# A change to a kernel

A Trainium2 kernel in raw Bass. Each change is traced through the code before it is run; then its result is given, and at the end why.

## The inputs

From the reference program:

~~~python
D_MODEL = 1024
BATCH = 1
SEQ = 512
DEPTH = 2
HEAD_DIM = 64
ATTN_W = D_MODEL // 2
N_Q_HEADS = ATTN_W // HEAD_DIM
N_KV_HEADS = N_Q_HEADS // 4
GQA_GROUP = N_Q_HEADS // N_KV_HEADS
KV_W = N_KV_HEADS * HEAD_DIM
CONV_W = D_MODEL // 4
CONV_HEADS = CONV_W // HEAD_DIM
CONV_K = 3
FFT_W = D_MODEL // 4
FFT_GROUP_DIM = 64
FFT_GROUPS = FFT_W // FFT_GROUP_DIM
MIX_W = ATTN_W + CONV_W + FFT_W
IN_SIZES = (ATTN_W, KV_W, KV_W, ATTN_W, CONV_W, CONV_W, CONV_W, CONV_W, FFT_W, FFT_W)
IN_W = sum(IN_SIZES)
GRID_W = 64
ROPE_THETA = 10000.0
ROPE_HALF = HEAD_DIM // 2
Q_BLOCK = 128
RMS_EPS = 1e-6
LN_EPS = 1e-5
DEEPNORM_ALPHA = (2 * DEPTH) ** 0.25
DEEPNORM_BETA = (8 * DEPTH) ** -0.25
ADA_SCALE = 0.1
N_EVEN = (DEPTH + 1) // 2
N_ODD = DEPTH // 2
D_FF = 2816
FFN_RES = 0.5
NORM_EPS = 1e-6
CHUNK = 64
CONV_W_2 = 4
GLA_HEADS = 4
GLA_DK = 64
GLA_DV = 128
GLA_LORA = 16
GLA_GATE_NORM = 16.0
GLA_QK = GLA_HEADS * GLA_DK
GLA_V = GLA_HEADS * GLA_DV
GDN_HEADS = 4
GDN_DK = 128
def setup_inputs(seed=0):
    out = dict(first_inputs(seed))
    for name, value in second_inputs(seed + 1).items():
        if name != "x":
            out[name + "_2"] = value
    return out
def setup_inputs(seed=0):
    import zlib
    import numpy as np
    out = dict(_drawn_inputs(seed))
    spreads = {}
    factors = {'b_ada': 4.133,
     'q_gain': 8.0,
     'k_gain': 8.0,
     'rwkv_a0_2': 3.509,
     'rwkv_k_k_2': 12.143,
     'rwkv_ln_w_2': 2.96,
     'rwkv_ln_b_2': 6.693,
     'lru_ba_2': 64.0,
     'lru_bx_2': 45.066,
     'lru_conv_b_2': 3.206}
    for name, (base, spread) in spreads.items():
        noise = np.random.default_rng([zlib.crc32(name.encode()), seed]).standard_normal(out[name].shape)
        drawn = base * np.exp(spread * noise) if base else spread * noise
        out[name] = __import__('jax').numpy.asarray(drawn.astype(out[name].dtype))
    for name, factor in factors.items():
        out[name] = (out[name] * factor).astype(out[name].dtype)
    return out
~~~

## The kernel

This version passes the check below. Parts that the changes do not touch are left out, as marked.

~~~python
from contextlib import ExitStack
import numpy as np
import concourse.bass as bass
from concourse import mybir
F32 = mybir.dt.float32
F32R = mybir.dt.float32r
ALU = mybir.AluOpType
ACT = mybir.ActivationFunctionType
AX_X = mybir.AxisListType.X
P = 128
D = 1024
T = 512
# ... lines 13 to 24 left out
LEAD = 3
# ... lines 26 to 28 left out
GA0, GC0, GF0, K0, Q0, V0, FU0, N_FIRST = 0, 4, 6, 8, 9, 13, 20, 22
CU, CC, CB = (14, 17), (15, 18), (16, 19)
ROPED = (K0, Q0, Q0 + 1, Q0 + 2, Q0 + 3)
# ... lines 32 to 39 left out
             **{U_DV + h: (8 + h, DV + h) for h in range(4)}}
U_SOLVE, U_STATE = 22, 25
GLR_ROW, DA_ROW, DB_ROW = 0, 32, 64
LX0, R0, RK0, RV0, WA0, GL0, N_ODD = 0, 0, 4, 8, 12, 13, 22
U_WA, U_K, U_V, U_GL, U_R, U_LY = 4, 5, 9, 13, 14, 18
SHIFTED = {U_WA: WA0, U_GL: GL0, **{U_K + j: RK0 + j for j in range(4)}, **{U_R + j: R0 + j for j in range(4)},
           **{U_V + j: RV0 + j for j in range(4)}}
STREAM = []
for _l in range(DEPTH):
    STREAM += [(f"first{_l}", N_FIRST, "k"), (f"firstout{_l}", KT, "k")]
for _i in range(DEPTH):
    for _j in range(2):
        for _q, _half in enumerate(HALVES):
            STREAM += [(f"ffn{_i}{_j}{_q}", 2 * _half, "k"), (f"down{_i}{_j}{_q}", 2 * KT, f"d{_q}")]
        if _j == 0:
            STREAM += [(f"mix{_i}", (N_EVEN, N_ODD)[_i % 2], "k"), (f"mixout{_i}", KT, "k")]
UNIT0, _n = {}, 0
for _name, _count, _kind in STREAM:
    UNIT0[_name] = _n
    _n += _count
N_UNITS = _n
IN_ARRAY, _m = {}, {"k": 0, "d0": 0, "d1": 0}
WIDTH = {"k": UNIT, "d0": HALVES[0] // 2 * P, "d1": HALVES[1] // 2 * P}
UNIT_WIDTH = []
for _name, _count, _kind in STREAM:
    IN_ARRAY[_name] = _m[_kind]
    _m[_kind] += _count
    UNIT_WIDTH += [WIDTH[_kind]] * _count
VECS = [("c", 8), ("bada", 48), ("qg", 2), ("kg", 2), ("cw", 12), ("lng", 16), ("lnb", 16),
        ("nw", 96), ("lorab", 2), ("glan", 1), ("gdnconv", 48), ("alog", 4), ("dtb", 4), ("gdnn", 1),
        ("mu", 14), ("w0", 4), ("a0", 4), ("kk", 4), ("ka", 4), ("rk", 4), ("lnw", 4), ("lnbb", 4),
        ("lconv", 16), ("lconvb", 4), ("lba", 4), ("lbx", 4), ("lam", 4),
        ("eps6", 1), ("eps6x4", 1), ("eps5", 1), ("epsg", 1), ("one", 1)]
VCOL, _n = {}, 0
for _name, _count in VECS:
    VCOL[_name] = _n
    _n += _count
# ... lines 77 to 83 stand in the diff
    _n += _count
NC = _n
SMALLS = [("fmix", 2 * 2 * P), ("lora", 2 * P), ("wa2", 4 * P), ("g2", 4 * P), ("lwa", 4 * P), ("lwx", 4 * P)]
SCOL, _n = {}, 0
for _name, _count in SMALLS:
    SCOL[_name] = _n
    _n += _count
NS = _n
def step_counter(name, sem, known, seen):
    count = [0]
    def signal(step=None):
        count[0] += 1
        if step is not None:
            assert (name, step) not in seen, step
            seen[name, step] = count[0]
        return sem, 1
    def so_far():
        return sem, count[0]
    def done(*step):
        return sem, known.get((name, step if len(step) > 1 else step[0]), 1)
    return signal, so_far, done
def write_program(nc, known, x_in, w_k, w_d0, w_d1, w_shift, w_ada, c_in, vec_in, cst_in, small_in, dft_in, out):
    with ExitStack() as ctx:
        def sb(name, shape, dt=F32):
            return ctx.enter_context(nc.sbuf_tensor(name, shape, dt))
        def sem(name):
            return ctx.enter_context(nc.semaphore(name))
        X = sb("residual", [P, KT, T])
        with nc.sbuf_tensor("work", [P, 48, T], F32) as BIG:
            pass
        HID = sb("hidden", [P, 24, T], F32R)
        sb("outputs", [P, 8, T])
        H = sb("normed", [P, 2 * KT, T], F32R)
        RING = sb("ring", [P, SLOTS, UNIT])
        WH = sb("weights_high", [P, SPLIT, UNIT], F32R)
        WL = sb("weights_low", [P, SPLIT, UNIT], F32R)
        CST = sb("constants", [P, NC])
        VEC = sb("vectors", [P, NV])
        SMALL = sb("small_weights", [P, NS])
        GATE = sb("silu_gate", [P, 4, T])
        RSTD = sb("rstd", [P, 2, T])
        MOD = sb("modulation", [P, 2, 24])
        SHIFT = sb("bias_offset", [P, 2 + KT])
        STAT = sb("softmax_stats", [P, 4, 32])
        LRUV = sb("lru_vectors", [P, 16])
        STATE = sb("state", [P, 4 * P])
        NORM = sb("norm_columns", [P, 12])
        PS = [ctx.enter_context(nc.psum_tensor(f"bank{i}", [P, T], F32)) for i in range(8)]
        w_loaded = [sem(f"w_loaded{i}") for i in range(SLOTS)]
        unit_high = sem("unit_high")
        unit_split = sem("unit_split")
        unit_used = sem("unit_used")
        vectors_in = sem("vectors_in")
        start_in = sem("start_in")
        x_loaded = [sem(f"x_loaded{i}") for i in range(4)]
        shift_in = [sem(f"shift_in{i}") for i in range(4)]
        c_copies_in = sem("c_copies_in")
        c_again_in = sem("c_again_in")
        scale_in = [sem(f"scale_in{u}") for u in range(KT)]
        ada_in = [sem(f"ada_in{i}") for i in range(8)]
# ... lines 144 to 149 stand in the diff
        act_signal, act_so_far, act_done = step_counter("act", sem("act_steps"), known, seen)
        dve_signal, dve_so_far, dve_done = step_counter("dve", sem("dve_steps"), known, seen)
        pool_signal, pool_so_far, pool_done = step_counter("pool", sem("pool_steps"), known, seen)
        def v(name, j=0):
            return VEC[:, VCOL[name] + j:VCOL[name] + j + 1]
        def cst(name, a=0, b=None):
            c, n = CCOL[name]
            return CST[:, c + a:c + (n if b is None else b)]
        def tile(i):
            return BIG[:, i, :]
        def by_tt(ap):
            return ap.rearrange("p (t c) -> p t c", t=TT)
        def by_chunk(ap):
            return ap.rearrange("p (n c) -> p n c", c=CH)
        def mask4(name):
            return cst(name).unsqueeze(1).broadcast_to([P, TT, P])
        def mask_chunks(name):
            return cst(name + "c").unsqueeze(1).broadcast_to([P, 4, CH])
        def compact(norm):
            return norm[0] in ("post", "pln") or norm == ("ln", 1) or norm[0] == "pre" and norm[1].startswith("mix")
        def col(tt, w=P):
            return slice(tt * w, tt * w + w)
        def loaded(u):
            return w_loaded[u % SLOTS], 16 * (u // SLOTS + 1)
        COUNT = {name: count for name, count, _ in STREAM}
        COPIED, n_copied = {}, 0
        for name, count, _ in STREAM:
            if name.startswith(("first", "mix")):
                COPIED[name] = n_copied
                n_copied += count
        def dense_bank(name, j):
            if name.startswith("firstout"):
                return PS[(1, 2, 3, 4, 5, 0)[j % 6]]
            if name == "mixout1":
                return PS[1 + j % 6]
            if name.startswith("first"):
# ... lines 186 to 193 left out
        def raw(j):
            return (cst("cos"), cst("sin"))[j % 2]
        def cumulated(j):
            return (tile(12), tile(23), tile(22), cst("sel"))[j]
        def gelu_input(i):
            return (raw(U_LY), raw(U_LY + 1), cst("sel"), tile(12))[i]
# ... lines 200 to 206 left out
        for q, half in enumerate(HALVES):
            FFN_GROUPS += [("pair", q, p, w) for p in range(half) for w in range(2)]
# ... lines 209 to 233 left out
        def ada_chunk(m):
            first = 0 if SCALE1 + 4 <= m < GATE1 else 24
            return BIG[:, first + 2 * (m % 4):first + 2 + 2 * (m % 4), :]
# ... lines 237 to 246 left out
        GSQ = [tile(25), tile(26), tile(27), cst("sel")]
        def gla_state(j, c):
            return tile(28 + 2 * j + (c - 1) // 4)[:, col((c - 1) % 4)]
        GC_ROWS, FADE = [cst("cos"), cst("sin")], [cst("sel"), STATE[:]]
        LOWER, SCORE, STATE_KEPT = [tile(28), tile(29)], [tile(30), tile(31)], tile(27)
        DXS, DXT = [tile(25), tile(26)], [cst("cos"), cst("sin")]
        DNT, DNXS = [tile(9), tile(10)], [cst("sel"), STATE[:]]
# ... lines 254 to 267 left out
        Z = [tile(40), tile(41), cst("sin"), cst("sel")]
# ... lines 269 to 327 left out
        def _(pool):
# ... lines 329 to 343 left out
            def dft_load(l):
                pool.wait_ge(tile_copied, COPIED[f"first{l}"] + N_FIRST)
# ... lines 346 to 362 left out
        def _(pe):
            def mm(o, lhsT, rhs, start=True, stop=True):
                return pe.matmul(o, lhsT, rhs, start=start, stop=stop, skip_group_check=True)
            def step(ins, *name):
                ins.then_inc(*pe_signal(name if len(name) > 1 else name[0]))
# ... lines 368 to 467 left out
                    step(ins, "meanspread", norm)
                    spread(norm)
                    stay_busy(PS[5], T, T // 2)
                else:
                    pe.wait_ge(*act_done("sq", norm, 6))
                    token_columns(PS[7], tile(6), True)
                    pe.wait_ge(*dve_done("qsum", norm))
                    token_columns(PS[7], tile(0), False)
                    pe.wait_ge(*dve_done("rsum", norm))
                    step(token_columns(PS[5], tile(17), True, True), "offset", norm)
                    step(mm(PS[6][:], cst("onesD"), tile(17)), "mean", norm)
                    pe.wait_ge(*act_done("sq", norm, KT - 1))
                    step(token_columns(PS[7], tile(7), False, True), "ms", norm)
                    spread(norm)
                    stay_busy(PS[5], *([T] * 4 if norm == ("pln", DEPTH - 1) else [T // 2]))
            def token_major(name, t0, n, bank):
                for t in range(n):
                    pe.wait_ge(tile_copied, COPIED[name] + t0 + t + 1)
                    for tt in range(TT):
                        ins = pe.transpose(PS[bank + t][:, col(tt)], tile(t0 + t)[:, col(tt)], cst("ident"))
                    step(ins, "turn", name, t)
            def first_block(l):
                name = f"first{l}"
                u0, c0 = UNIT0[name], COPIED[name]
                def part(j, a, b):
                    o, wh, wl = dense_bank(name, j)[:], WH[:, (u0 + j) % SPLIT, :], WL[:, (u0 + j) % SPLIT, :]
                    if a == 0:
                        pe.wait_ge(unit_split, u0 + j + 1)
                        if j >= FILLING + 2:
                            pe.wait_ge(tile_copied, c0 + j - 1)
                        elif FILLING > j >= 4:
                            pe.wait_ge(tile_copied, c0 + j - 3)
                    for k in range(a, b):
                        ins = product(o, wh[:, col(k)], wl[:, col(k)], H[:, k, :], H[:, KT + k, :], k == 0, k == KT - 1)
                    if b == KT:
                        ins.then_inc(unit_used, 1)
# ... lines 504 to 514 stand in the diff
                if l == 0:
                    pe.wait_ge(consts_in, 32)
                for j in range(K0 + 1, FILLING):
                    part(j, 0, 4)
                    if j - K0 - 1 < 5:
                        rms(j - K0 - 1)
# ... lines 521 to 528 stand in the diff
                        part(FILLING + at // KT, at % KT, at % KT + 1)
                def scores(p):
                    t, qt = p // 4, p % 4
                    pe.wait_ge(*dve_done("rope", l, t + 1))
                    if p == 0:
                        pe.wait_ge(*act_done("turn", name, 0))
                    if p >= 2:
                        pe.wait_ge(*act_done("exp", l, p - 2, 1))
                    if p >= 6 and p % 4 == 2:
                        pe.wait_ge(*dve_done("yattn", l, t - 1))
                    for s in range(2):
                        r = slice(64 * s, 64 * s + 64)
                        ins = mm(PS[2 * (p % 2) + s][:], tile(Q0 + t)[r, col(qt)], tile(K0)[r, :])
                    step(ins, "score", l, p)
                def turn(p, s):
                    pe.wait_ge(*dve_done("probs", l, p, s))
                    if p:
                        pe.wait_ge(*act_done("pT", l, p - 1, s))
                    else:
                        pe.wait_ge(tile_copied, c0 + FILLING)
                    for st in range(TT):
                        ins = pe.transpose(PS[4 + s][:, col(st)], probs(p, s)[:, col(st)], cst("ident"))
                    step(ins, "turned", l, p, s)
                def values(t):
                    pe.wait_ge(*act_done("pT", l, 4 * t + 3, 1))
                    if t < 3:
                        pe.wait_ge(*act_done("exp", l, 4 * t + 4, 0))
                    for st in range(TT):
                        for s in range(2):
                            ins = mm(PS[0][64 * s:64 * s + 64, :], tile(V0)[:, st * P + 64 * s:st * P + 64 * s + 64],
                                     tile(24 + 4 * s + st), start=(st == 0), stop=(st == TT - 1))
                    step(ins, "attn", l, t)
                def fourier_mix():
                    pe.wait_ge(tile_copied, c0 + FU0 + 1)
                    fm = SMALL[:, SCOL["fmix"] + l * 2 * P:SCOL["fmix"] + (l + 1) * 2 * P]
                    mm(PS[6][:, 0:2 * P], cst("c64"), fm)
                    step(mm(PS[6][:, 2 * P:4 * P], cst("s64"), fm), "fmix", l)
# ... lines 566 to 641 left out
            def ffn(f):
# ... lines 643 to 652 left out
                for q, half in enumerate(HALVES):
                    u0 = UNIT0[f"ffn{f}{q}"]
                    first = 0
                    if q == 0:
# ... lines 657 to 661 left out
                        first = LEAD
                    for j in range(first, 2 * half):
# ... lines 664 to 670 left out
                    u0, n = UNIT0[f"down{f}{q}"], half // 2
                    for t in range(KT - 2 if q == 1 else KT):
                        bank_free("down", q, t)
                        for part in range(2):
# ... lines 675 to 677 left out
                            for k in range(n):
# ... lines 679 to 681 left out
                                ins = product(o, wh[:, col(k)], wl[:, col(k)], HID[:, x, :], HID[:, 12 + x, :],
                                              x == 0, x == half - 1)
# ... lines 684 to 720 left out
            def last_tiles(f):
# ... lines 722 to 734 left out
                if f == LAST:
                    products(6, 0, 0)
                    step(products(6, 1, 0), "half", f, 6, 0)
                    products(7, 0, 0)
                    step(products(7, 1, 0), "half", f, 7, 0)
                    products(6, 0, 1)
                    mean_square(f, 0)
                    step(products(6, 1, 1), "half", f, 6, 1)
                    spread_half(f, 0)
                    products(7, 0, 1)
                    step(products(7, 1, 1), "half", f, 7, 1)
# ... lines 746 to 748 left out
                else:
                    products(6, 0, 0)
                    products(6, 0, 1).then_inc(unit_used, 1)
                    step(products(6, 1, 0), "half", f, 6, 0)
                    products(7, 0, 0)
                    step(products(7, 1, 0), "half", f, 7, 0)
# ... lines 755 to 759 left out
            def last_mix_tiles(f, banks_copied):
# ... lines 761 to 772 left out
                step(products(6, 0, 0, KT), "half", f, 6, 0)
                step(products(7, 0, 0, KT), "half", f, 7, 0)
# ... lines 775 to 779 left out
            def even_mixer():
# ... lines 781 to 799 left out
                def decay_inputs():
                    pe.wait_ge(*act_done("gate", 1))
                    pick = cst("ident", DA_ROW, DA_ROW + 64).rearrange("p (w x) -> p w x", w=2)[:, :, 0:4]
                    for tt in range(TT):
                        ins = mm(PS[7][:, 8 * tt:8 * tt + 8].rearrange("p (w h) -> p w h", w=2), tile(SM)[:, col(tt)], pick)
                    step(ins, "small")
                def decay_sums():
# ... lines 807 to 809 left out
                    mm(PS[7][:, 16:32], cst("blk1"), small(C_G))
                    for r in range(2):
                        ins = mm(PS[7][:, 32 + 16 * r:48 + 16 * r],
                                 cst("blk1", CH * r, CH * r + 1).broadcast_to([P, P]), small(C_G))
# ... lines 814 to 889 left out
                def decay_rows(g):
                    pe.wait_ge(*act_done("glasq", g))
                    pe.wait_ge(*dve_done("gcrows", g))
                    mm(PS[3 + g][:], cst("blk1"), GC_ROWS[g], stop=False)
# ... lines 894 to 1113 left out
            def odd_projection():
# ... lines 1115 to 1148 left out
                def key_squares():
                    pe.wait_ge(*act_done("rgate", 2))
                    for j in range(4):
                        pe.wait_ge(*act_done("kksq", j))
                        ins = mm(PS[6][32 * j:32 * j + 32, :], cst("blk1")[:, 32:96:2], tile(22 + j))
                    step(ins, "kk2")
                def key_roots(j):
# ... lines 1156 to 1158 left out
                    step(mm(PS[6 + j % 2][:], cst("pick")[:, col(j)], tile(22)), "kroot", j)
                def bonus(j):
                    pe.wait_ge(*dve_done("bonus0", j))
                    step(mm(PS[4 + j][:], cst("blk1"), GATE[:, j, :]), "bonus", j)
# ... lines 1163 to 1191 left out
            def rwkv():
# ... lines 1193 to 1311 left out
                def group_norm(tt, stage):
                    if stage == 0:
# ... lines 1314 to 1316 left out
                        step(mm(PS[0].rearrange("p (j c) -> p j c", j=4), cst("blk64"), BIG[:, 0:4, col(tt)]), "gmean", tt)
                    elif stage == 1:
                        pe.wait_ge(*act_done("gsq", tt))
                        for j in range(4):
                            ins = mm(PS[0][32 * j:32 * j + 32, 0:P], cst("blk64")[:, 32:96:2], tile(22)[:, col(j)])
                        step(ins, "gvar", tt)
                    elif stage == 2:
                        pe.wait_ge(*dve_done("grstd", tt))
                        for j in range(4):
                            ins = mm(PS[0][:, col(j)], cst("pick")[:, col(j)], tile(12)[:, 0:P])
# ... lines 1327 to 1356 left out
                for half in range(2):
                    a, b = 2 * half, 2 * half + 1
                    to_sum(a)
                    to_sum(b)
                    for level in range(1, LEVELS):
                        c = level - 1
                        together = half == 1 and c < 4
# ... lines 1364 to 1423 left out
        def _(act):
# ... lines 1425 to 1480 left out
            def junction(f):
# ... lines 1482 to 1484 left out
                def squared(t, h):
# ... lines 1486 to 1489 left out
                    else:
                        act.wait_ge(*pe_done("half", f, t, 0))
# ... lines 1492 to 1536 left out
                    if name.startswith("firstout"):
                        l = int(name[8])
                        if j == 4:
                            act.wait_ge(*pe_done("mean4", ("pln", l)))
                            a(tile(18), PS[6][:], ACT.Copy, "mean4", ("pln", l), scale=2.0, chain=False)
                            shifted_squares(0, l)
                            shifted_squares(1, l)
                        elif j == 5:
                            for k in (2, 3, 4):
                                shifted_squares(k, l)
                        elif j == 6:
                            shifted_squares(5, l)
                            shifted_squares(6, l)
                        elif j == 7:
                            root_table()
            def square_of_output(norm, k, source):
                if k == 0:
                    a(GATE[:, 2, :], source, ACT.Square, "osq", norm, 0, chain=False)
                else:
                    if k >= 3:
                        act.wait_ge(*dve_done("total", norm, k - 2))
                    a(GATE[:, k % 2, :], source, ACT.Square, "osq", norm, k, chain=False)
            def pre_norm(name, w, after):
                for k in range(KT):
                    act.wait_ge(*after(k))
                    a(H[:, k, :], X[:, k, :], ACT.Copy, "t", name, k, scale=v("nw", w * 8 + k), chain=False)
                    a(tile(k), X[:, k, :], ACT.Square, "sq", name, k, chain=False)
            def turned(name, t0, n, bank):
                for t in range(n):
                    act.wait_ge(*pe_done("turn", name, t))
                    a(tile(t0 + t), PS[bank + t][:], ACT.Copy, "turn", name, t, chain=False)
            def first_block(l):
                name = f"first{l}"
                u0, c0 = UNIT0[name], COPIED[name]
                def evict(j, func):
                    act.wait_ge(unit_used, u0 + j + 1)
                    if K0 <= j < V0:
# ... lines 1574 to 1583 stand in the diff
                        a(tile(17 + i), PS[6][:], ACT.Sqrt, "rsd", l, i, bias=v("eps6"), chain=False)
                    elif j == V0:
                        turned(name, V0, 1, 1)
                def turned_probs(p, s):
                    act.wait_ge(*pe_done("turned", l, p, s))
                    if p % 4 == 0 and p:
                        act.wait_ge(*pe_done("attn", l, p // 4 - 1))
                    a(BIG[:, 24 + 4 * s:28 + 4 * s, col(p % 4)], by_tt(PS[4 + s][:]), ACT.Copy, "pT", l, p, s, chain=False)
                def ft(tt):
                    act.wait_ge(*pe_done("ft", l, tt))
                    a(tile(TURNED_BY_FT[tt]), PS[6 + tt][:], ACT.Copy, "ft", l, tt, chain=False)
                def high_of_output(k):
                    act.wait_ge(*(dve_done("yattn", l, k) if k < 4 else dve_done("conv", l, k - 4) if k < 6 else
                                  dve_done("four", l, k - 6)))
                    a(H[:, k, :], tile(Y_FIRST[k]), ACT.Copy, "t", f"firstout{l}", k, chain=False)
                for p in range(PAIRS + 1):
                    if p % 2 == 0 and 2 <= p <= 12:
                        if p == 2:
                            act.wait_ge(*dve_done("rope", l, 4))
                        evict(FILLING + p // 2 - 1, ACT.Copy)
                    if p == 12:
                        act.wait_ge(*dve_done("conv", l, 1))
                        act.wait_ge(*pe_done("fmix", l))
                        a(GATE[:, 2, :], PS[6][:], ACT.Copy, "fmix", l, chain=False)
                    for s in range(2):
                        if p < PAIRS:
                            act.wait_ge(*dve_done("negmax", l, p, s))
                            if p >= 2:
                                act.wait_ge(*pe_done("turned", l, p - 2, s))
                            w = 2 * p + s
                            a(probs(p, s), PS[2 * (p % 2) + s][:], ACT.Exp, "exp", l, p, s, bias=STAT[:, 1, w:w + 1],
                              scale=0.125, accum=STAT[:, 2, w:w + 1], chain=False)
                    for s in range(2):
                        if p:
                            turned_probs(p - 1, s)
                        if p == 13:
                            ft(s)
# ... lines 1621 to 1627 left out
            def ffn(f):
                for q, half in enumerate(HALVES):
# ... lines 1630 to 1634 left out
                    for p in range(half):
# ... lines 1636 to 1928 left out
            def rwkv():
# ... lines 1930 to 1949 left out
                for half in range(2):
                    for level in range(1, LEVELS):
                        if half == 1 and level in (3, 5):
                            output(level // 2 - 1)
                        for tt in (2 * half, 2 * half + 1):
                            act.wait_ge(*(dve_done("xs", tt, level) if level < LEVELS - 1 else pe_done("xt", tt, level)))
                            a(XT[tt % 2], PS[2 * (tt % 2) + 1][:], ACT.Copy, "xt", tt, level, chain=False)
                    for tt in (2 * half, 2 * half + 1):
# ... lines 1958 to 2000 left out
            for l in range(DEPTH):
# ... lines 2002 to 2014 left out
                for k in range(KT):
                    act.wait_ge(*dve_done("t", f"first{l}", k))
                    a(H[:, k, :], tile(8 + k), ACT.Identity, "t", f"first{l}", k, bias=MOD[:, l, k:k + 1], chain=False)
# ... lines 2018 to 2022 left out
            for i in range(DEPTH):
                if i == 0:
                    pre_norm("00", 0, lambda k: dve_done("x", "first", 1, k))
# ... lines 2026 to 2040 left out
        def _(dve):
            ve = nc.vector
            def d(ins, *name, chain=True, pair=False):
                ins.then_inc(*dve_signal((name if len(name) > 1 else name[0]) if name else None))
                steps, value = dve_so_far()
                if pair:
                    dve.wait_ge(steps, value - 1)
                elif chain:
                    dve.wait_ge(steps, value)
# ... lines 2050 to 2076 left out
            def normed_input(l, after):
                for k in range(KT + 1):
                    if k < KT:
                        d(stt(tile(8 + k), tile(8 + k), MOD[:, l, 8 + k:9 + k], PS[7][:] if l else RSTD[:, 1, :], ALU.mult, ALU.mult),
                          "t", f"first{l}", k, chain=False)
                    if k:
                        dve.wait_ge(*act_done("t", f"first{l}", k - 1))
                        d(stt(H[:, KT + k - 1, :], tile(7 + k), MOD[:, l, k - 1:k], H[:, k - 1, :].bitcast(F32),
                              ALU.add, ALU.subtract), "h", f"first{l}", k - 1, chain=False)
# ... lines 2086 to 2152 left out
            def last_norm(l):
                for k in range(KT + 2):
# ... lines 2155 to 2158 left out
                    if 0 < k <= KT:
                        dve.wait_ge(*dve_done("xn", ("pln", l), k - 1))
                        d(ve.tensor_scalar(X[:, k - 1, :], X[:, k - 1, :], v("lnb", 8 * l + k - 1), None, ALU.add),
                          "x", "first", l, k - 1, chain=False)
# ... lines 2163 to 2200 left out
            def downed_half(f, t, h):
                if h and f != LAST:
                    dve.wait_ge(unit_used, last_used(f, t))
                else:
                    dve.wait_ge(*pe_done("half", f, t, h))
# ... lines 2206 to 2253 left out
                        reciprocal_half(f, 1)
                low_half(KT - 2, 0)
                low_half(KT - 1, 0)
                scaled(0, 1)
                scaled(1, 1)
                low(u + 3)
                for k in range(2, KT):
                    scaled(k, 1)
                    low_half(k - 2, 1)
                low_half(KT - 2, 1)
                low_half(KT - 1, 1)
            def ada(q, u):
                l, part = divmod(q, 3)
                m = (q - 2) * KT + u
                if q == 1:
                    dve.wait_ge(scale_in[u], 16)
                else:
                    dve.wait_ge(ada_signal(m), 16 * (1 if SCALE1 + 4 <= m < GATE1 else m // 4 + (m < GATE1)))
                w = scale_chunk(u) if q == 1 else ada_chunk((q - 2) * KT + u)
                d(ve.scalar_tensor_tensor(out=w, in0=w, scalar=v("one"), in1=BIG[:, 22:24, :], op0=ALU.mult, op1=ALU.mult,
                                          accum_out=MOD[:, l, 8 * part + u:8 * part + u + 1]), "ada", q - 1, u,
                  chain=(u == KT - 1))
                if u == KT - 1:
                    m = MOD[:, l, 8 * part:8 * part + 8]
                    d(stt(m, m, 1.0 if part else 0.0, VEC[:, VCOL["bada"] + 8 * q:VCOL["bada"] + 8 * q + 8], ALU.add, ALU.add),
                      chain=(q == 1))
            def shift():
                dve.wait_ge(*pe_done("mod", 1))
                d(ve.tensor_tensor(MOD[:, 0, 0:8], PS[7][:, 0:8], VEC[:, VCOL["bada"]:VCOL["bada"] + 8], ALU.add), "shift0",
                  chain=False)
            def first_block(l):
                name = f"first{l}"
                u0, c0 = UNIT0[name], COPIED[name]
                def normed(i):
                    dve.wait_ge(*act_done("rsd", l, i))
                    r, x = tile(17 + i), tile(ROPED[i])
# ... lines 2290 to 2298 stand in the diff
                    low(u0 + j + SPLIT)
                    if l == 0:
                        if j == K0 + 1:
                            dve.wait_ge(consts_in, 32)
                        for m in range(2 * j, 2 * j + 2) if j < KT else ():
                            ada(2 + m // KT, m % KT)
                    elif j < KT:
                        ada(2 + GATE1 // KT, j)
                    if K0 <= j < V0:
                        dve.wait_ge(tile_copied, c0 + j + 1)
                        normed(j - K0)
                    if 2 <= j - K0 < 7:
                        roped(j - K0 - 2)
                def largest(p, s):
                    w = 2 * p + s
                    d(ve.reduce_max(STAT[:, 0, w:w + 1], PS[2 * (p % 2) + s][:], AX_X))
                    d(ve.tensor_scalar(STAT[:, 1, w:w + 1], STAT[:, 0, w:w + 1], -0.125, None, ALU.mult),
                      "negmax", l, p, s, chain=False)
                def scaled_probs(p, s):
                    w = 2 * p + s
                    dve.wait_ge(*act_done("exp", l, p, s))
                    d(ve.reciprocal(STAT[:, 3, w:w + 1], STAT[:, 2, w:w + 1]))
                    d(ve.tensor_scalar(probs(p, s), probs(p, s), STAT[:, 3, w:w + 1], None, ALU.mult), "probs", l, p, s)
                def gated(t):
                    dve.wait_ge(*pe_done("attn", l, t))
                    d(ve.tensor_tensor(tile(Q0 + t), PS[0][:], tile(GA0 + t), ALU.mult), "yattn", l, t, chain=False)
                def conv(j, part):
                    u, y, w = GATE[:, 3, :], tile(CU[j]), 6 * l + j
                    if part == 0:
                        dve.wait_ge(tile_copied, c0 + CB[j] + 1)
                        d(ve.tensor_tensor(u, tile(CC[j]), tile(CU[j]), ALU.mult))
                        d(ve.tensor_scalar(y, u, v("cw", w + 2), None, ALU.mult))
                    elif part == 1:
                        d(stt(y[:, 1:T], u[:, 0:T - 1], v("cw", w), y[:, 1:T], ALU.mult, ALU.add))
                        d(stt(y[:, 0:T - 1], u[:, 1:T], v("cw", w + 4), y[:, 0:T - 1], ALU.mult, ALU.add))
                    else:
# ... lines 2335 to 2426 left out
            def ffn(f):
# ... lines 2428 to 2431 left out
                for q, half in enumerate(HALVES):
                    up, down = UNIT0[f"ffn{f}{q}"], UNIT0[f"down{f}{q}"]
                    for p in range(half):
# ... lines 2435 to 2859 left out
            def rwkv():
# ... lines 2861 to 2928 left out
                for half in range(2):
                    a, b = 2 * half, 2 * half + 1
                    start_inverse(a)
                    start_inverse(b)
                    for level in range(1, LEVELS):
                        c = level - 1
                        together = half == 1 and c < 4
# ... lines 2936 to 2994 left out
                for stage in range(4):
                    group_norm(3, stage)
            dve.wait_ge(vectors_in, 16)
            first_norm()
            bias_mean()
            low(LEAD)
            first_block(0)
            residual(0)
            following_norm(1)
            first_block(1)
            residual(1)
            last_norm(1)
            for i in range(DEPTH):
                pre_norm(f"{i}0", 6 * i, UNIT0[f"ffn{i}00"])
                ffn(f"{i}0")
                junction(f"{i}0")
                pre_norm(f"mix{i}", 6 * i + 2, UNIT0[f"mix{i}"])
                if i % 2 == 0:
                    even_mixer()
                else:
                    odd_projection()
                    rwkv()
                for k in range(KT - 2):
                    dve.wait_ge(tile_copied, COPIED[f"mixout{i}"] + k + 1)
                    total_of_output(f"mix{i}", k)
                    low(UNIT0[f"mixout{i}"] + k + SPLIT)
                junction(f"mix{i}")
                pre_norm(f"{i}1", 6 * i + 4, UNIT0[f"ffn{i}10"])
                ffn(f"{i}1")
                if i + 1 < DEPTH:
                    junction(f"{i}1")
                else:
                    last_output(LAST)
    return seen
def _units(w, k_tiles=KT):
    k, n = w.shape
# ... lines 3031 to 3036 stand in the diff
    heads, k_units, down0, down1 = _heads_order(), [], [], []
    for l in range(DEPTH):
# ... lines 3039 to 3045 stand in the diff
    def ffn(i, j):
        at = 0
        for half, down in zip(HALVES, (down0, down1)):
            f = slice(at * P, (at + half) * P)
            g, u = _units(a["ffn_w_gate_2"][i, j][:, f]), _units(a["ffn_w_up_2"][i, j][:, f])
            k_units.append(np.stack([g, u], 1).reshape(2 * half, P, UNIT))
            w = a["ffn_w_down_2"][i, j][f].reshape(2, half // 2, P, KT, P)
            down.append(w.transpose(3, 0, 2, 1, 4).reshape(2 * KT, P, half // 2 * P))
            at += half
    for i in range(DEPTH):
        ffn(i, 0)
        if i % 2 == 0:
            w = a["even_w_in_2"][i // 2]
            small = np.zeros((D, P), w.dtype)
            small[:, GLR_ROW:GLR_ROW + 16] = w[:, 1536:1552]
            small[:, DA_ROW:DA_ROW + 4] = w[:, 3600:3604]
            small[:, DB_ROW:DB_ROW + 4] = w[:, 3604:3608]
            k_units.append(_units(np.concatenate(
                [small, w[:, 256:512], w[:, :256], w[:, 512:1024], w[:, 2064:2576], w[:, 1552:2064], w[:, 2576:3088],
                 w[:, 3088:3600], w[:, 1024:1536]], 1)))
            k_units.append(_units(a["even_w_out_2"][i // 2]))
        else:
            w = a["odd_w_in_2"][i // 2]
            k_units.append(_units(np.concatenate(
                [w[:, 1792:2304], w[:, 1536:1664], w[:, 512:1024], w[:, 1024:1536], w[:, 1664:1792], w[:, :512],
                 w[:, 2304:2816]], 1)))
            w = a["odd_w_out_2"][i // 2]
            k_units.append(_units(np.concatenate([w[512:], w[:512]], 0)))
        ffn(i, 1)
    return np.concatenate(k_units), np.concatenate(down0), np.concatenate(down1)
def _vectors(a):
    dt = a["x"].dtype
    out = np.zeros((P, NV), dt)
    def put(name, x, rows=slice(None)):
# ... lines 3080 to 3087 stand in the diff
    put("nw", _columns(a["norm_w_2"]))
    put("lorab", _columns(a["gla_lora_b_2"]))
    put("glan", _columns(a["gla_norm_2"]))
    put("gdnconv", _columns(a["gdn_conv_2"]))
    put("alog", a["gdn_a_log_2"][0:1])
    put("dtb", a["gdn_dt_bias_2"][0:1])
    put("gdnn", _columns(a["gdn_norm_2"]))
    for name, key in (("mu", "rwkv_mu"), ("w0", "rwkv_w0"), ("a0", "rwkv_a0"), ("kk", "rwkv_k_k"), ("ka", "rwkv_k_a"),
                      ("rk", "rwkv_r_k"), ("lnw", "rwkv_ln_w"), ("lnbb", "rwkv_ln_b"), ("lconv", "lru_conv_w"),
                      ("lconvb", "lru_conv_b"), ("lba", "lru_ba"), ("lbx", "lru_bx"), ("lam", "lru_lambda")):
        put(name, _columns(a[key + "_2"]))
    for name, value in (("eps6", 1e-6), ("eps6x4", 4e-6), ("eps5", 1e-5), ("epsg", 64e-5), ("one", 1.0)):
        out[:, VCOL[name]] = value
    return out
def _small_weights(a):
    dt = a["x"].dtype
    out = np.zeros((P, NS), dt)
    for l in range(DEPTH):
        for g in range(4):
            j, s = g // 2, 64 * (g % 2)
            c = SCOL["fmix"] + l * 2 * P + j * P + s
            out[s:s + 64, c:c + 64] = a["f_mix"][l, g]
    out[0:16, SCOL["lora"]:SCOL["lora"] + 2 * P] = a["gla_lora_w2_2"][0]
    out[0:64, SCOL["wa2"]:SCOL["wa2"] + 4 * P] = a["rwkv_w2_2"][0]
    out[64:128, SCOL["wa2"]:SCOL["wa2"] + 4 * P] = a["rwkv_a2_2"][0]
    out[:, SCOL["g2"]:SCOL["g2"] + 4 * P] = a["rwkv_g2_2"][0]
    for b in range(8):
        j, s = b // 2, 64 * (b % 2)
        for name, key in (("lwa", "lru_wa_2"), ("lwx", "lru_wx_2")):
            c = SCOL[name] + j * P + s
            out[s:s + 64, c:c + 64] = a[key][0, b]
    return out
def _constants():
    f32 = np.float32
    out = np.zeros((P, NC), f32)
    def put(name, x):
        c, n = CCOL[name]
        out[:, c:c + n] = x
    half = 32
    inv_freq = (f32(1.0) / (f32(10000.0) ** (np.arange(0, half, 2, dtype=f32) / f32(half)))).astype(f32)
# ... lines 3128 to 3141 stand in the diff
    put("ident", np.eye(P))
    put("incl", same & (query >= key))
    put("strict", same & (query > key))
    blocks = {name: out[0:CH, CCOL[name][0]:CCOL[name][0] + CH] for name in ("ident", "incl", "strict")}
    for b in range(LEVELS):
        w = 1 << b
        level = (key // (2 * w) == query // (2 * w)) & (key // w % 2 == 0) & (query // w % 2 == 1)
        blocks[f"lev{b}"] = level[0:CH, 0:CH] if b == 0 else level[0:CH, 0:CH].T
    for name, block in blocks.items():
        put(name + "c", np.concatenate([block, block], 0))
    put("hidec", np.where(p[:, None] % CH > np.arange(CH)[None, :], -1e30, 0.0))
    put("onesD", 1.0 / D)
    put("ones128", 1.0 / P)
    put("ones1", 1.0)
    put("blk1", (key // 64 == query // 64))
    put("blk64", (key // 64 == query // 64) / 64.0)
    for h in range(4):
        c = CCOL["sel"][0] + h * P
        out[DA_ROW + h, c:c + P] = 1.0
        out[DB_ROW + h, c:c + P] = 1.0
    pick = np.zeros((P, 4, P), f32)
    for j in range(4):
        pick[32 * j, j, 0:64] = 1.0
        pick[32 * j + 16, j, 64:P] = 1.0
    put("pick", pick.reshape(P, 4 * P))
    d = np.arange(64)
    turn = 2 * np.pi * ((d[:, None] * d[None, :]) % 64) / 64
    for name, m in (("c64", np.cos(turn)), ("s64", np.sin(turn))):
        put(name, np.kron(np.eye(2), m))
    t = np.arange(T)
    turn = 2 * np.pi * ((t[:, None] * t[None, :]) % T) / T
    scale = 1.0 / np.sqrt(T * 64.0)
    dft = np.stack([np.cos(turn) * scale, -np.sin(turn) * scale])[:, 0:T // 2]
    dft[1, 0] = np.cos(turn[T // 2]) * scale
    dft = dft.reshape(2, 2, P, T).transpose(2, 0, 1, 3).reshape(P, 4, T)
    return out, dft.astype(f32)
def kernel(**inputs):
# ... lines 3179 to 3184 left out
    w_shift = a["w_ada"][0, :, 0:D].reshape(KT, P, 2, T).transpose(1, 2, 0, 3).reshape(P, 16, T)
    w_ada = np.stack([a["w_ada"][l, :, q * D:q * D + D].T.reshape(KT, P, 2, T).transpose(1, 0, 2, 3).reshape(P, 16, T)
                      for l in range(DEPTH) for q in range(3) if l or q])
    c_in = np.broadcast_to(a["c"].reshape(1, 2, T), (P, 2, T))
    constants, dft = _constants()
    x = a["x"][0].T.reshape(KT, P, T).transpose(1, 0, 2)
# ... lines 3191 to 3204 left out
    return y.transpose(1, 0, 2).reshape(D, T).T.reshape(1, T, D)
~~~

## The check

Each version is built for the chip and then run in the instruction-level simulator with its race detector on. The run must end, and the outputs must be finite and agree with the reference within bounds. A version can fail by a data race, a semaphore race, a deadlock, NaN or inf, wrong values, a read of memory that it has not written, or a refusal by the build. The simulator fills memory that was never written with NaN and refuses most reads of bytes that still belong to an earlier tile.

## Change 1, to the kernel above

~~~diff
--- before.py
+++ after.py
@@ -77,7 +77,7 @@
 NV = _n
 CSTS = [("ident", P), ("onesD", P), ("cos", T), ("sin", T), ("reset", T), ("incl", P), ("strict", P),
         *[(f"{m}c", CH) for m in ("ident", "incl", "strict", *[f"lev{b}" for b in range(LEVELS)])], ("hidec", CH), ("ones128", P), ("ones1", P),
-        ("blk1", P), ("blk64", P), ("perm", P), ("sel", 4 * P), ("c64", P), ("s64", P), ("pick", 4 * P)]
+        ("blk1", P), ("blk64", P), ("sel", 4 * P), ("c64", P), ("s64", P), ("pick", 4 * P)]
 CCOL, _n = {}, 0
 for _name, _count in CSTS:
     CCOL[_name] = (_n, _count)
@@ -144,6 +144,7 @@
         tile_copied = sem("tile_copied")
         consts_in = sem("consts_in")
         dft_in_s = sem("dft_in")
+        half_turned = sem("half_turned")
         out_stored = sem("out_stored")
         seen = {}
         pe_signal, pe_so_far, pe_done = step_counter("pe", sem("pe_steps"), known, seen)
@@ -504,11 +505,6 @@
                 def rms(i):
                     pe.wait_ge(*act_done("rsq", l, i))
                     step(mm(PS[6][:], cst("blk64"), tile(17 + i)), "rms", l, i)
-                def rot(i):
-                    pe.wait_ge(*dve_done("rn", l, i))
-                    if i:
-                        pe.wait_ge(*dve_done("rotated", l, i - 1))
-                    step(mm(PS[7][:], cst("perm"), tile(ROPED[i])), "rot", l, i)
                 leading_units(u0, [dense_bank(name, j)[:] for j in range(LEAD)], name)
                 for j in range(LEAD, K0 + 1):
                     part(j, 0, KT)
@@ -521,8 +517,6 @@
                     if j == V0 + 1:
                         token_major(name, V0, 1, 1)
                     part(j, 4, KT)
-                    if j - K0 >= 3:
-                        rot(j - K0 - 3)
                 def fill(p, i):
                     at = 4 * p + i
                     if p < 12:
@@ -1574,10 +1568,16 @@
                         a(tile(17 + j - K0), dense_bank(name, j)[:], ACT.Square, "rsq", l, j - K0, chain=False)
                     nc.scalar.activation(tile(j), dense_bank(name, j)[:], func).then_inc(tile_copied, 1)
                     high(u0 + j + SPLIT)
+                def half_turn(i):
+                    act.wait_ge(*dve_done("rn", l, i))
+                    for b in range(0, P, 32):
+                        act.dma_start(tile(17 + i)[b:b + 32], tile(ROPED[i])[b ^ 32:(b ^ 32) + 32]).then_inc(half_turned, 16)
                 for j in range(K0):
                     evict(j, ACT.Silu)
                 for j in range(K0, FILLING):
                     evict(j, ACT.Copy)
+                    if j >= K0 + 2 and j - K0 - 2 < len(ROPED):
+                        half_turn(j - K0 - 2)
                     if j < V0:
                         i = j - K0
                         act.wait_ge(*pe_done("rms", l, i))
@@ -2290,9 +2290,9 @@
                     d(ve.reciprocal(r, r))
                     d(stt(x, x, v("qg" if i else "kg", l), r, ALU.mult, ALU.mult), "rn", l, i)
                 def roped(i):
-                    dve.wait_ge(*pe_done("rot", l, i))
+                    dve.wait_ge(half_turned, 64 * (len(ROPED) * l + i + 1))
                     r, x = tile(17 + i), tile(ROPED[i])
-                    d(ve.tensor_tensor(r, PS[7][:], cst("sin"), ALU.mult), "rotated", l, i, chain=False)
+                    d(ve.tensor_tensor(r, r, cst("sin"), ALU.mult), chain=False)
                     d(ve.tensor_tensor(x, x, cst("cos"), ALU.mult))
                     d(ve.tensor_tensor(x, x, r, ALU.add), "rope", l, i)
                 for j in range(FILLING):
@@ -3031,6 +3031,8 @@
     return w.reshape(k_tiles, P, n // P, P).transpose(2, 1, 0, 3).reshape(n // P, P, k_tiles * P)
 def _columns(a):
     return a.reshape(-1, P).T
+def _half_turn_order(n):
+    return np.arange(n).reshape(-1, 2, 2, 16).swapaxes(1, 2).reshape(n)
 def _heads_order():
     return np.concatenate([np.arange(h * 64, h * 64 + 64) for t in range(4) for h in (t, 4 + t)])
 def _weights(a):
@@ -3039,7 +3041,7 @@
         w = a["w_in"][l]
         cu, cb, cc, gc, fu, gf = (w[:, c:c + 256] for c in range(1280, 2816, 256))
         k_units.append(_units(np.concatenate(
-            [w[:, 768 + heads], gc, gf, w[:, 512:640], w[:, heads], w[:, 640:768],
+            [w[:, 768 + heads], gc, gf, w[:, 512 + _half_turn_order(P)], w[:, heads[_half_turn_order(512)]], w[:, 640:768],
              cu[:, :P], cc[:, :P], cb[:, :P], cu[:, P:], cc[:, P:], cb[:, P:], fu], 1)))
         w = a["w_out"][l]
         k_units.append(_units(np.concatenate([w[heads], w[512:]], 0)))
@@ -3080,8 +3082,8 @@
         out[rows, VCOL[name]:VCOL[name] + x.shape[1]] = x
     put("c", _columns(a["c"][0]))
     put("bada", np.concatenate([_columns(b) for b in a["b_ada"]], 1))
-    put("qg", np.concatenate([a["q_gain"], a["q_gain"]], 1).T)
-    put("kg", np.concatenate([a["k_gain"], a["k_gain"]], 1).T)
+    put("qg", np.concatenate([a["q_gain"], a["q_gain"]], 1).T[_half_turn_order(P)])
+    put("kg", np.concatenate([a["k_gain"], a["k_gain"]], 1).T[_half_turn_order(P)])
     put("cw", np.concatenate([_columns(w) for w in a["conv_w"]], 1))
     put("lng", np.concatenate([_columns(w) for w in a["ln_g"]], 1))
     put("lnb", np.concatenate([_columns(w) for w in a["ln_b"]], 1))
@@ -3128,14 +3130,9 @@
     row, column = np.arange(T) // 64, np.arange(T) % 64
     p = np.arange(P)
     position = np.where((p % 64 < half)[:, None], row, column).astype(f32)
-    angle = position * inv_freq[p % 16][:, None]
+    angle = (position * inv_freq[p % 16][:, None])[_half_turn_order(P)]
     put("cos", np.cos(angle))
-    put("sin", np.sin(angle))
-    perm = np.zeros((P, P), f32)
-    first = p % 32 < 16
-    perm[p[first] + 16, p[first]] = -1.0
-    perm[p[~first] - 16, p[~first]] = 1.0
-    put("perm", perm)
+    put("sin", np.sin(angle) * np.where(p % 64 < half, f32(-1.0), f32(1.0))[:, None])
     put("reset", (np.arange(T) % CH != 0).astype(f32))
     key, query = p[:, None], p[None, :]
     same = key // CH == query // CH
~~~

### Trace

1. The hunks in order.
 - CSTS: drops `perm`; later constant columns move down by 128.
 - Semaphores: adds one `half_turned`.
 - PE: removes `rot(i)` (writes PS[7], reads `perm` and tile(ROPED[i])) and its calls.
 - ACT: adds `half_turn(i)`, four DMAs into tile(17+i), each 32 partitions from tile(ROPED[i]) at `b ^ 32`, each `+16` on `half_turned`; called at j = K0+2 to K0+6.
 - DVE: `roped(i)` waits `half_turned >= 64*(5*l+i+1)` and multiplies tile(17+i) by `sin` in place.
 - Host: `_half_turn_order` permutes K and Q columns, both gains, and the cos/sin rows; `sin` takes the sign.

2. Is the permutation right? Per 64 rows, `reshape(-1, 2, 2, 16).swapaxes(1, 2)` turns blocks A,B,C,D into A,C,B,D. The old `perm` gave A the value -B, B the value +A, and likewise C and D. Rows now are A 0-15, C 16-31, B 32-47, D 48-63. `b ^ 32` for b = 0, 32, 64, 96 reads 32, 0, 96, 64, so A gets B, C gets D, and the reverse. The sign is -1 where `p % 64 < half`, in new row numbers, which are A and C. The angle is permuted by the same order. `heads[_half_turn_order(512)]` permutes inside each head, K likewise, so score dot products are unchanged. Gains follow in `qg` and `kg`. V and the output weights keep their order, as the scores sum out the row dimension. The values agree.

3. Are the new operands legal? Source and destination are SBUF, fp32 on both sides, so there is no cast. Partitions come from dim 0, and each slice has 32 rows of 2 KiB. A plain DMA issued from ACT is allowed. The DVE multiply takes two SBUF inputs, both starting at partition 0. The largest wait is 64*10 = 640, matching 2*5*4*16 = 640 increments.

4. Who owns tile(17+i) when the DMA writes it? The `rsq` square is written there, `rms` on PE reads it, ACT waits `pe_done("rms", l, i)` and writes the root, and DVE reciprocates and reads it in `rn`. `half_turn(i)` waits `dve_done("rn", l, i)`, which follows all of them. That closes the overwrite. The source tile(ROPED[i]) is final at `rn`, so the read sees written bytes.

5. Does a later evict reach tile(17..21) too early? From `at = 4 * p + i` and p < 12, there are 48 parts over KT = 8, hence 6 filling units and FILLING = 16. Evicts up to j = 15 write tiles up to 15 plus square tiles 17 to 21, one per i. evict(16) onward stands behind `if p == 2: act.wait_ge(*dve_done("rope", l, 4))`. So tile 17 is not overwritten before `roped` is finished with it.

6. Which waits left with `rot`? They are PE on `rn` i, and PE on `rotated` i-1, the latter protecting PS[7] between rotations. PS[7] is no longer touched by either. `scores` still waits `dve_done("rope", l, t + 1)`. PE reaches scores only with rope done, and values in K0 with t + 1 >= 1 imply rope 0 by DVE order. Other readers of `perm`, if any, would be in lines left out; none is printed.

7. Is there a deadlock? ACT at j = 10: evict(10), half_turn(0) waits rn 0 (DVE j = 8), then root 2. DVE at j = 10: normed(2) needs root 2, then roped(0) waits for half_turn(0), already issued. ACT at j = 11: half_turn(1) needs rn 1 (DVE j = 9), then root 3. DVE at j = 11: normed(3), roped(1). ACT at j = 14: half_turn(4) needs rn 4, DVE j = 12, after roped(1). That is satisfied with half_turn(0) and (1) issued earlier. No cycle appears.

8. Can the wait in `roped(0)` be met by other increments? For l = 0 the value is 64, that is four DMAs from half_turn(0). The question is whether half_turn(1), on the same `half_turned`, can be in flight before those four finish.
 - Its only explicit wait is rn 1, which DVE signals at j = 9, before roped(0).
 - On ACT between them stand root 2 (on PE's rms 2, from a square) and evict(11) on `unit_used` u0+12. PE part(11) waits `unit_split` u0+12 and `tile_copied` c0+8. DVE's splits run ahead by SPLIT: `low(u0+j+SPLIT)` precedes `roped` in each trip, so with SPLIT at least 1, unit 11 is split by trip 10, before roped(0).
 - `rms` waits only for ACT squares. Nothing waits for completion of half_turn(0).
 So eight DMAs can be in flight on one semaphore before the wait at 64.

9. Does the ACT queue order save it? No: the Trainium skill's page "DMA: Bandwidth & Descriptors" says completion is not FIFO per issuing engine, and that two DMAs in flight on one semaphore let the later one's engine increments fill the earlier one's count. Here 48 from half_turn(0) plus 16 from half_turn(1) also make 64. `roped(0)` would then multiply a tile with a 32-row block not yet landed, and overwrite x while the DMA still reads it.

10. How far does the overlap go? half_turn(2) needs rn 2, signalled in DVE trip 10 before roped(0), so even a third set may be outstanding. half_turn(3) needs rn 3, which follows roped(0). For i = 1 the same holds at 128: half_turn(2) and (3) need rn 2 and rn 3, both before roped(1). Only i = 4 has no later set within its layer. For l = 1, rn(1, 0) follows all ropes of l = 0, so layers do not mix.

11. Could the time gap hide it? half_turn(1) follows a whole unit of matmuls later, so in a plain timed run the first four may well land before. The check's race detector looks for ordering, though, and there is none. Some other loads here use arrays such as `x_loaded`, `shift_in` and `scale_in`, one semaphore per transfer in flight; `half_turned` is single.

12. Weighing: values, space, legality and progress hold in the printed lines. The fault is the shared semaphore at `dve.wait_ge(half_turned, 64 * (len(ROPED) * l + i + 1))`, first at l = 0, i = 0. The data race on tile(17) and tile(K0) is its consequence, and the wait itself is met by ambiguous increments first. The forecast is a semaphore race.

Verdict before the run: it fails with a semaphore race (chance of passing: 12 in 100).

### Result

The version failed with a semaphore race.

~~~text
SemaphoreRace: DVE (I-19626) waits for semaphore $138 half_turned >= 64, which can be met by Activation (I-16103) (incremented it to 16), Activation (I-16104) (incremented it to 32), Activation (I-16105) (incremented it to 48), Activation (I-16106) (incremented it to 64) and also by Activation (I-16116) (incremented it to 80), Activation (I-16117) (incremented it to 96), Activation (I-16118) (incremented it to 112), Activation (I-16119) (incremented it to 128): on hardware the wait may pass after either.
~~~

## Trying a fix

Steps 8 and 9 found it. The message's wait, `half_turned >= 64`, is `roped(0)` at layer 0; Activation I-16103 to I-16106 are `half_turn(0)`, and I-16116 to I-16119, reaching 128, are `half_turn(1)`. A repair must give each overlapping set its own count.

~~~diff
--- before.py
+++ after.py
@@ -145,5 +145,5 @@
         consts_in = sem("consts_in")
         dft_in_s = sem("dft_in")
-        half_turned = sem("half_turned")
+        half_turned = [sem(f"half_turned{i}") for i in range(len(ROPED))]
         out_stored = sem("out_stored")
         seen = {}
@@ -1572,5 +1572,5 @@
                     act.wait_ge(*dve_done("rn", l, i))
                     for b in range(0, P, 32):
-                        act.dma_start(tile(17 + i)[b:b + 32], tile(ROPED[i])[b ^ 32:(b ^ 32) + 32]).then_inc(half_turned, 16)
+                        act.dma_start(tile(17 + i)[b:b + 32], tile(ROPED[i])[b ^ 32:(b ^ 32) + 32]).then_inc(half_turned[i], 16)
                 for j in range(K0):
                     evict(j, ACT.Silu)
@@ -2291,5 +2291,5 @@
                     d(stt(x, x, v("qg" if i else "kg", l), r, ALU.mult, ALU.mult), "rn", l, i)
                 def roped(i):
-                    dve.wait_ge(half_turned, 64 * (len(ROPED) * l + i + 1))
+                    dve.wait_ge(half_turned[i], 64 * (l + 1))
                     r, x = tile(17 + i), tile(ROPED[i])
                     d(ve.tensor_tensor(r, r, cst("sin"), ALU.mult), chain=False)
~~~

Each `roped(i)` now waits for exactly its four DMAs: 64 in layer 0, 128 in layer 1. The layer 1 DMAs wait for `rn` of that layer, which DVE signals after the layer 0 wait, so they cannot fill the earlier count. Four more semaphores are needed; the message's number 138 leaves likely room below 256. The remaining risk is a second fault, in left-out readers of these tiles or in the values, which the early stop hid. Chance of passing: 86 in 100.

The patched version passed the check.

The pass confirms that five semaphores, one for each i, remove the ambiguous wait, and that no second fault that the check can see stood behind it; the patched version was not run on a chip. This is a cure: each wait counts the full sum of its own sets, 64 or 128. It takes four more semaphores, while different sets may still be in flight together. A count for each set is not the only repair, as the try has it: on the single semaphore, ordering each set after the wait for the set before it, or after that set's increments, would also remove the ambiguity (not run). The printed lines show no other place to mend.

## Why change 1 failed

The deciding rule is in the message and in the Trainium skill's page "DMA: Bandwidth & Descriptors": increments of another DMA in flight can fill a shared count, so a threshold below the full sum of the increments in flight names no one set. Before the change `roped(i)` waited on a PE step for PS[7], with no DMA involved. A chip could be harmed: a multiply by `sin` could read rows not yet landed (not run).

The trace in hindsight. Step 8 decided it and step 9 supplied the rule. Recounted and holding: rn 1 in trip 9, `roped(0)` in trip 10, largest wait 64 * 10 = 640, six filling units, FILLING = 16. The message confirms the first two sets. It does not settle step 10's third set, nor the later pairs at 128 and above. In the patched version the check found no fault in the permutation, operands, space and progress that steps 2 to 7 examine. Step 11 rested on guesses: the time gap, and one transfer in flight per semaphore for those other loads, whose issuing lines are left out. Step 8 could not examine the waits inside `high` and `low`, whose bodies are left out; the message bears its conclusion out.

To carry over. When groups of DMAs are counted on one running semaphore, check for each wait whether a later group's increments are ordered after that wait, or after all the increments that the wait counts; if they are ordered after neither, a cumulative threshold does not identify the intended group.
